# A change to a kernel

A Trainium2 kernel in raw Bass for eight cores. Each change is traced through the code before it is run; then its result is given, and at the end why.

## The inputs

From the reference program:

~~~python
D_MODEL = 1024
BATCH = 4
SEQ = 8192
DEPTH = 2
A_WIDTH = D_MODEL // 2
CONV_WIDTH = 3
B_WIDTH = D_MODEL // 2
POOL_WINDOWS = (2, 4, 8, 16)
B_GROUPS = len(POOL_WINDOWS)
B_GROUP_DIM = B_WIDTH // B_GROUPS
EVEN_IN = 4 * A_WIDTH + 2 * B_WIDTH
EVEN_MIX = A_WIDTH + B_WIDTH
C_WIDTH = D_MODEL
C_HEADS = 8
C_HEAD_DIM = C_WIDTH // C_HEADS
CHUNK = 128
ODD_IN = 3 * C_WIDTH
N_EVEN = (DEPTH + 1) // 2
N_ODD = DEPTH // 2
EPS = 1e-6
def setup_inputs(seed: int = 0) -> dict:
    key = jax.random.key(seed)
    ks = jax.random.split(key, 16)
    f32 = jnp.float32
    nrm = lambda k, shape, s: jax.random.normal(k, shape, f32) * s
    return {
        "x": nrm(ks[0], (BATCH, SEQ, D_MODEL), 1.0),
        "pre_norm": 1.0 + nrm(ks[1], (DEPTH, D_MODEL), 0.05),
        "post_norm": 1.0 + nrm(ks[2], (DEPTH, D_MODEL), 0.05),
        "even_w_in": nrm(ks[3], (N_EVEN, D_MODEL, EVEN_IN), D_MODEL ** -0.5),
        "even_conv_w": nrm(ks[4], (N_EVEN, CONV_WIDTH, A_WIDTH), CONV_WIDTH ** -0.5),
        "even_pool_w": nrm(ks[5], (N_EVEN, B_GROUPS, B_GROUP_DIM, B_GROUP_DIM), B_GROUP_DIM ** -0.5),
        "even_pool_scale": 1.0 + nrm(ks[6], (N_EVEN, B_WIDTH), 0.1),
        "even_w_out": nrm(ks[7], (N_EVEN, EVEN_MIX, D_MODEL), EVEN_MIX ** -0.5),
        "odd_w_in": nrm(ks[8], (N_ODD, D_MODEL, ODD_IN), D_MODEL ** -0.5),
        "odd_ln_g": 1.0 + nrm(ks[9], (N_ODD, C_WIDTH), 0.05),
        "odd_ln_b": nrm(ks[10], (N_ODD, C_WIDTH), 0.02),
        "odd_w_s": nrm(ks[11], (N_ODD, C_HEADS, CHUNK, CHUNK), CHUNK ** -0.5),
        "odd_b_s": 1.0 + nrm(ks[12], (N_ODD, C_HEADS, CHUNK), 0.1),
        "odd_w_out": nrm(ks[13], (N_ODD, C_WIDTH, D_MODEL), C_WIDTH ** -0.5),
    }
~~~

## The kernel

This version passes the check below. Parts that the changes do not touch are left out, as marked.

~~~python
import numpy as np
import concourse.bass as bass
import concourse.mybir as mybir
from concourse.bass_utils import run_bass_kernel_spmd
from contextlib import ExitStack
F32 = mybir.dt.float32
BF16 = mybir.dt.bfloat16
AF = mybir.ActivationFunctionType
ALU = mybir.AluOpType
NCORES = 8
D = 1024
T = 512
NT = 8
NB = 2 * NT
HAL = 16
EPS = 1e-6
NA = 115
NA2 = 256
RING = 6
def layer_of(k):
    return 0 if k < NT else 1
def _order():
    st = [("ldp", -1, 0), ("ldp", 0, 0), ("ldp", 0, 1), ("ldp", 0, 2), ("ldp", 0, 3), ("w0", 0, 0), ("w0", 0, 1),
          ("sq", -1, 0), ("var", -1, 0), ("pre", -1, 0), ("tr", -1, 0), ("w0", 0, 2)]
    for h in range(2):
        for u in (2 * h, 2 * h + 1):
            st += [("sq", 0, u)]
        st += [("var", 0, h), ("w0", 0, 3 + h)]
        for u in (2 * h, 2 * h + 1):
            st += [("pre", 0, u), ("tr", 0, u)]
    for k in range(NB):
        p, n = k - 1, k + 1
        last = n == NB
        def nxt(*kinds):
            return [] if last else [(kind, n, i) for kind, i in kinds]
        def prv(*kinds):
            return [] if p < 0 else [(kind, p, i) for kind, i in kinds]
        def prv0(*kinds):
            return prv(*kinds) if p >= 0 and layer_of(p) == 0 else []
        head = []
        if k >= 2:
# ... lines 42 to 46 left out
        mid1 = prv(("st", 0), ("ldr", 2))
        mid2 = prv(("st", 1), ("ldr", 3))
# ... lines 49 to 52 left out
        if k == 0:
            head = []
            mid1 = []
            mid2 = [("ldp", 1, 0), ("ldp", 1, 1), ("ldp", 1, 2), ("ldp", 1, 3)]
        if k == 1:
            head = [("ldr", 0, 0), ("ldr", 0, 1), ("ldp", 2, 0), ("ldp", 2, 1), ("ldp", 2, 2), ("ldp", 2, 3)]
        def out(u):
            return prv(("out", u), ("pvar", u))
        if layer_of(k) == 0:
            halo = [("A", -1, 0)] if k == 0 else []
            st += head
            if k == 0:
                st += [("plw", 0, 0), ("w0", 0, 5), ("w0", 0, 6)]
            st += halo + [("A", k, 0)] + nxt(("sq", 0), ("sq", 1)) * (k > 0) + prv0(("mix", 3))
            st += ([("B", -1, 0)] if k == 0 else []) + [("B", k, 0)]
            st += prv(("out", 0)) + [("mix", k, 0)] + nxt(("var", 0)) * (k > 0) + prv(("pvar", 0)) + [("conv", k, 0)]
            st += prv(("pst", 0)) + mid1
            if k == 0:
                st += [("w0", 0, 7), ("w0", 0, 8), ("w0", 0, 9)]
            st += ([("A", -1, 1)] if k == 0 else []) + [("A", k, 1)]
            st += (nxt(("pre", 0), ("pre", 1)) if k > 0 else []) + [("conv", k, 1)]
            st += prv(("out", 1), ("pvar", 1)) + (nxt(("sq", 2)) if k > 0 else []) + prv(("pst", 1)) + mid2
            if k == 0:
                st += [("w0", 0, 10), ("w0", 0, 11)]
# ... lines 77 to 95 left out
            st += prv(("out", 3), ("pvar", 3)) + nxt(("tr", 3)) * (k > 0) + [("conv", k, 3)] + prv(("pst", 3))
            st += nxt(("tr", 2), ("tr", 3)) * (k == 0)
            st += ([("B", -1, 3)] if k == 0 else []) + [("B", k, 3)]
            if k == 2:
                st += [("setup1", 2, 0), ("setup2", 2, 0), ("wv", 2, 0)]
            if k == NT - 1:
                st += [("wuz", k, 6), ("wuz", k, 7)]
        else:
            st += head
            st += [("V", k, 0), ("vn", k, 0)] + prv0(("mix", 3)) + nxt(("sq", 0))
            st += [("V", k, 1), ("vn", k, 1)] + nxt(("sq", 1))
            st += [("out", p, 0), ("pvar", p, 0)] + nxt(("var", 0)) + [("pst", p, 0)] + mid1
            if k == NT:
                st += [("wout1", k, 0)]
            st += [("V", k, 2), ("vn", k, 2)] + nxt(("pre", 0))
            st += [("V", k, 3), ("vn", k, 3)] + nxt(("pre", 1))
            st += [("out", p, 1), ("pvar", p, 1), ("pst", p, 1)] + mid2
            st += [("H", k, 0), ("S", k, 0), ("yh", k, 0)] + nxt(("tr", 0), ("sq", 2))
            st += [("S", k, 1), ("H", k, 1), ("yh", k, 1)] + nxt(("tr", 1), ("sq", 3))
            st += [("S", k, 2), ("H", k, 2), ("yh", k, 2)] + nxt(("var", 1))
            st += [("out", p, 2), ("pvar", p, 2)] + nxt(("pre", 2)) + [("pst", p, 2)] + mid3
            st += [("S", k, 3), ("H", k, 3), ("yh", k, 3)] + nxt(("pre", 3))
            st += [("S", k, 4), ("H", k, 4), ("yh", k, 4)] + nxt(("tr", 2))
            st += [("S", k, 5), ("H", k, 5), ("yh", k, 5)] + nxt(("tr", 3))
            st += [("out", p, 3), ("pvar", p, 3), ("pst", p, 3)]
            st += [("S", k, 6), ("H", k, 6), ("yh", k, 6)]
            st += [("S", k, 7), ("H", k, 7), ("yh", k, 7)]
    k = NB - 1
    st += [("st", k - 1, 3), ("ldr", k, 2), ("ldr", k, 3)]
    for u in range(4):
        st += [("out", k, u), ("pvar", k, u), ("pst", k, u), ("st", k, u)]
    return st
ORDER = _order()
def _numbered(kinds):
    return {s: n + 1 for n, s in enumerate(s for s in ORDER if s[0] in kinds)}
def build_nc():
    TOK = NT * T
    nc = bass.Bass("TRN2", target_bir_lowering=False, dynamic_dma_scratch_size=4096)
    dt = nc.dram_tensor
    x_d = dt("x", [TOK, D], F32, kind="ExternalInput").ap()
# ... lines 136 to 149 left out
    with es:
        def sb(name, shape, dtype):
            return es.enter_context(nc.sbuf_tensor(name, shape, dtype))
        def ps(name, shape, dtype):
            return es.enter_context(nc.psum_tensor(name, shape, dtype))
        def sem(name):
            return es.enter_context(nc.semaphore(name))
# ... lines 157 to 176 left out
        vbuf = sb("vbuf", [128, 4, D], BF16)
        tmpo = [sb(f"tmpo{i}", [128, D], F32) for i in range(2)]
        gpo = sb("gpo_sb", [128, 2, D], F32)
# ... lines 180 to 184 left out
        plw = sb("plw_bf", [128, 4, 128], BF16)
        identb = sb("identb", [128, 128], BF16)
        small = sb("small", [128, 288], F32)
        psG = [ps(f"psG{i}", [128, 2 * 512], F32) for i in range(3)]
        psO = ps("psO", [128, D], F32)
# ... lines 190 to 195 left out
        s_wv = sem("wv_in")
        s_wz = [sem(f"wz{h}_in") for h in range(8)]
        s_ones, s_zero, s_rcnt, s_ident, s_masked, s_rows, s_cterm = [
            sem(n) for n in ("ones_done", "zeroed", "rcnt_done", "ident_done", "masked", "rowsums", "cterm_done")]
        p_tr, p_ch, p_mix, p_v, p_sv, p_out = [
            sem(n) for n in ("pe_tr", "pe_chunk", "pe_mix", "pe_v", "pe_sv", "pe_out")]
        a_sq, a_xs, a_xa, a_za, a_xp, a_zp, a_vn, a_zh, a_po = [
            sem(n) for n in ("act_sq", "act_xs", "act_xa", "act_za", "act_xp", "act_zp", "act_vn", "act_zh", "act_po")]
        d_var, d_xs, d_hT, d_halo, d_h, d_g, d_c1, d_c2, d_xh, d_sum, d_pool, d_edge, d_yb, d_bn, d_agg, d_lnv, \
            d_nm, d_sv, d_uz, d_pv, d_to = [
                sem(n) for n in ("dve_var", "dve_xs", "dve_hT", "dve_halo", "dve_h", "dve_g", "dve_c1", "dve_c2",
                                 "dve_xh", "dve_sum", "dve_pool", "dve_edge", "dve_yb", "dve_bn", "dve_agg",
                                 "dve_lnv", "dve_nm", "dve_sv", "dve_uz", "dve_pv", "dve_to")]
        g_r, g_c0, g_ya, g_lr, g_yh, g_pr, g_add = [
            sem(n) for n in ("pool_r", "pool_c0", "pool_ya", "pool_lr", "pool_yh", "pool_pr", "pool_add")]
        block = es.enter_context(nc.Block())
        cwc = lambda j, i: cst[:, 16 + j * 3 + i:17 + j * 3 + i]
        pscl = lambda j: cst[:, 28 + j:29 + j]
        lngc = lambda h: cst[:, 32 + h:33 + h]
        lnbc = lambda h: cst[:, 40 + h:41 + h]
        neghalf = lambda n: cst[:, 112:112 + n]
        rcnt = lambda g: small[:, 224 + g * 16:240 + g * 16]
        identf = cst2[:, 0:128]
# ... lines 219 to 222 left out
        c_ss = lambda k, a, b: col(k, a, b)
        c_r = lambda k, a, b: col(k, 8 + a, 8 + b)
        c_var = lambda k, a, b: col(k, 4 + a, 4 + b)
        c_pss = lambda k, u: col(k, 12 + u, 13 + u)
        c_pv = lambda k, u: col(k, 16 + u, 17 + u)
        c_pr = lambda k, u: col(k, 20 + u, 21 + u)
        c_ln = lambda k, u, a, b: col(k, 24 + u * 20 + a, 24 + u * 20 + b)
        nSq, nVar, nPre, nTr, nA, nB, nV, nH, nS, nOut, nSt = [
            _numbered((kind,)) for kind in ("sq", "var", "pre", "tr", "A", "B", "V", "H", "S", "out", "st")]
        realA = {s: n + 1 for n, s in enumerate(s for s in ORDER if s[0] == "A" and s[1] >= 0)}
        realB = {s: n + 1 for n, s in enumerate(s for s in ORDER if s[0] == "B" and s[1] >= 0)}
        nXs = nSq
        parts = {"A": ("xa", "gc", "za", "gb"), "B": ("xp", "zp"), "mix": ("m",), "V": ("v0", "v1"), "H": ("z", "u"),
                 "S": ("s",), "tr": ("t",), "setup1": ("r0", "r1")}
        units, nCh = [], {}
        for s in ORDER:
            for part in (("ha",) if s[0] == "A" and s[1] < 0 else ("xp",) if s[0] == "B" and s[1] < 0
                         else parts.get(s[0], ())):
                units.append((s, part))
                if s[0] in ("A", "B", "H"):
                    nCh[s, part] = len(nCh) + 1
        number = {q: n for n, q in enumerate(units)}
        def bank(s, part):
            n = number[s, part] % 6
            return psG[n // 2][:, (n % 2) * 512:(n % 2 + 1) * 512]
        uses = [s for s in ORDER if s[0] in ("ldp", "ldr")]
        use = {s: n for n, s in enumerate(uses)}
        row = lambda kind, k, u: ring[use[kind, k, u] % RING]
        loaded = lambda kind, k, u: (s_ld[use[kind, k, u] % RING], 16 * (use[kind, k, u] // RING + 1))
        stored, out_of = {}, [0] * RING
        for s in ORDER:
            if s[0] == "st":
                r = use["ldr", s[1], s[2]] % RING
                out_of[r] += 1
                stored[s] = (s_st[r], 16 * out_of[r])
        def pso(k, u):
            return psO[:, :] if k < NB - 1 or u == 0 else psG[u - 1][:, :]
        @block.sync
        def _(e):
            e.dma_start(out=cst[:, :], in_=cst_d[:, :]).then_inc(s_cst, 16)
            e.dma_start(out=cst2[:, :], in_=cst2_d[:, :]).then_inc(s_id, 16)
            def ring_free(s):
                n = use[s] - RING
                if n < 0:
                    return
                kind, k, u = uses[n]
                if kind == "ldp":
                    e.wait_ge(a_xs, nPre["pre", k, u])
                    e.wait_ge(d_xs, nPre["pre", k, u])
                else:
                    e.wait_ge(*stored["st", k, u])
            for s in ORDER:
                kind, k, u = s
                if kind in ("ldp", "ldr"):
                    ti = max(k, 0) % NT
                    rows = HAL if k < 0 else 128
                    src = xh_d if k < 0 else (x_d if layer_of(k) == 0 else x1_d)[ti * T + u * 128:ti * T + u * 128 + 128, :]
                    ring_free(s)
                    if layer_of(k) == 1:
                        e.wait_ge(*stored["st", k - NT, u])
                    if k == 1 and kind == "ldp" and u == 0:
                        e.wait_ge(s_w0[4], 16)
                    if k == 1 and kind == "ldp" and u == 2:
                        e.wait_ge(s_w0[6], 16)
                    e.dma_start(out=row(kind, k, u)[0:rows, :], in_=src).then_inc(loaded(kind, k, u)[0], 16)
                    if s == ("ldp", 1, 3):
                        e.dma_start(out=gpo[:, :, :], in_=gpo_d.rearrange("p (l d) -> p l d", l=2)).then_inc(s_gpo, 16)
                    if s == ("ldp", 2, 3):
                        e.dma_start(out=wm, in_=wst_d[:, :]).then_inc(s_wst, 16)
                        e.dma_start(out=cterm[:, :, :], in_=bsb_d.rearrange("p (h t) -> p h t", h=8)).then_inc(s_bsb, 16)
                elif kind == "st":
                    ti = k % NT
                    dst = (x1_d if layer_of(k) == 0 else out_d)[ti * T + u * 128:ti * T + u * 128 + 128, :]
                    e.wait_ge(g_add, nOut["out", k, u])
                    e.dma_start(out=dst, in_=row("ldr", k, u)[:, :]).then_inc(stored[s][0], 16)
            for r in range(RING):
                e.wait_ge(s_st[r], 16 * out_of[r])
        @block.tensor
        def _(e):
            def bank_free(s, part):
                n = number[s, part] - 6
                if n >= 0:
                    released(*units[n])
            def released(q, part):
                if part == "ha" or part == "gc":
                    e.wait_ge(d_h, nA[q])
                elif part == "xa":
                    e.wait_ge(a_xa, nA[q])
                elif part == "za":
                    e.wait_ge(a_za, realA[q])
                elif part == "gb":
                    e.wait_ge(d_g, realA[q])
                elif part == "xp":
                    e.wait_ge(a_xp, nB[q])
                elif part == "zp":
                    e.wait_ge(a_zp, realB[q])
                elif part == "m":
                    e.wait_ge(d_yb, realB["B", q[1], q[2]])
                elif part == "v0":
                    e.wait_ge(a_vn, 2 * nV[q] - 1)
                elif part == "v1":
                    e.wait_ge(a_vn, 2 * nV[q])
                elif part == "z":
                    e.wait_ge(a_zh, nH[q])
                elif part == "u":
                    e.wait_ge(d_uz, nH[q])
                elif part == "s":
                    e.wait_ge(d_sv, nS[q])
                elif part == "t":
                    e.wait_ge(d_hT, nTr[q])
                elif part == "r0":
                    e.wait_ge(s_cterm, 4)
                elif part == "r1":
                    e.wait_ge(s_cterm, 8)
            def chunk(slot, dst, rhs):
                for dk in range(8):
                    i = e.matmul(out=dst, lhsT=Win[:, slot, dk, :], rhs=rhs[:, dk, :], start=(dk == 0), stop=(dk == 7))
                return i
            e.wait_ge(s_ident, 1)
            for s in ORDER:
                kind, k, j = s
                if kind == "tr":
                    rows = HAL if k < 0 else 128
                    xi = xs[(nXs["sq", k, j] - 1) % 4]
                    dst = bank(s, "t").bitcast(BF16)
                    e.wait_ge(a_xs, nPre["pre", k, j])
                    e.wait_ge(d_xs, nPre["pre", k, j])
                    bank_free(s, "t")
                    for dk in range(8):
# ... lines 352 to 354 left out
                elif kind in ("A", "B") and k < 0:
                    e.wait_ge(d_hT, nTr["tr", -1, 0])
                    if kind == "A":
                        bank_free(s, "ha")
# ... lines 359 to 365 left out
                elif kind in ("A", "B"):
                    if j == 0 and kind == "A":
                        e.wait_ge(d_hT, nTr["tr", k, 3])
                    for i, part in enumerate(parts[kind]):
                        if k == 0 and i % 2 == 0:
# ... lines 371 to 381 left out
                elif kind == "V":
                    e.wait_ge(d_hT, nTr["tr", k, 3])
                    if nV[s] == 1:
                        e.wait_ge(s_wv, 64)
# ... lines 386 to 405 left out
                elif kind == "setup1":
                    e.wait_ge(s_ones, 1)
                    e.wait_ge(s_masked, 1)
                    for half in range(2):
                        bank_free(s, f"r{half}")
                        e.matmul(out=bank(s, f"r{half}"), lhsT=onesf[:, :], rhs=wm[:, half * 512:(half + 1) * 512],
                                 start=True, stop=True).then_inc(s_rows, 1)
                elif kind == "out":
                    l = layer_of(k)
                    if k == NB - 1 and j > 0:
                        for b in (2 * j - 2, 2 * j - 1):
                            released(*units[max(n for n in range(len(units)) if n % 6 == b)])
                    elif nOut[s] > 1:
                        e.wait_ge(d_to, nOut[s] - 1)
                    if l == 0:
                        e.wait_ge(g_ya, realA["A", k, 3])
                        e.wait_ge(d_yb, realB["B", k, 3])
                    else:
                        e.wait_ge(g_yh, nH["H", k, 7])
                    if k in (0, NT):
                        e.wait_ge(s_wo[l], 64)
                    for eh in range(2):
                        for ck in range(8):
                            i = e.matmul(out=pso(k, j)[:, eh * 512:(eh + 1) * 512],
                                         lhsT=yT[par(k)][:, ck, j * 128:(j + 1) * 128],
                                         rhs=Wout[l][:, ck, eh * 512:(eh + 1) * 512], start=(ck == 0), stop=(ck == 7))
                    i.then_inc(p_out, 1)
        @block.scalar
        def _(e):
            e.wait_ge(s_zero, 1)
            for s in ORDER:
                kind, k, j = s
                if kind == "sq":
                    rows = HAL if k < 0 else 128
                    e.wait_ge(*loaded("ldp", k, j))
                    if nXs[s] > 4:
                        e.wait_ge(p_tr, nXs[s] - 4)
                    e.activation(out=xs[(nXs[s] - 1) % 4][0:rows, :], in_=row("ldp", k, j)[0:rows, :], func=AF.Square,
                                 accum_out=c_ss(k, j, j + 1)[0:rows, :]).then_inc(a_sq, 1)
                elif kind == "pre":
                    rows = HAL if k < 0 else 128
                    e.wait_ge(g_r, nVar["var", k, j // 2])
                    e.activation(out=xs[(nXs["sq", k, j] - 1) % 4][0:rows, 0:512], in_=row("ldp", k, j)[0:rows, 0:512],
                                 func=AF.Copy, scale=c_r(k, j, j + 1)[0:rows, :]).then_inc(a_xs, 1)
                elif kind == "A" and k < 0:
                    e.wait_ge(p_ch, nCh[s, "ha"])
                    if nA[s] > 2:
                        e.wait_ge(d_h, nA[s] - 2)
                    e.activation(out=tmpa[nA[s] % 2][:, 0:2], in_=bank(s, "ha")[:, HAL - 2:HAL],
                                 func=AF.Copy).then_inc(a_xa, 1)
                elif kind == "A":
                    e.wait_ge(p_ch, nCh[s, "xa"])
                    if nA[s] > 2:
                        e.wait_ge(d_h, nA[s] - 2)
                    e.activation(out=tmpa[nA[s] % 2][:, :], in_=bank(s, "xa"), func=AF.Copy).then_inc(a_xa, 1)
                    e.wait_ge(p_ch, nCh[s, "za"])
                    if realA[s] > 2:
                        e.wait_ge(g_ya, realA[s] - 2)
                    e.activation(out=tmps[realA[s] % 2][:, :], in_=bank(s, "za"), func=AF.Silu).then_inc(a_za, 1)
                elif kind == "B" and k < 0:
                    e.wait_ge(p_ch, nCh[s, "xp"])
                    e.activation(out=xpbuf[j][:, 0:HAL], in_=bank(s, "xp")[:, 0:HAL], func=AF.Copy).then_inc(a_xp, 1)
                elif kind == "B":
                    e.wait_ge(p_ch, nCh[s, "xp"])
                    if k > 0:
                        e.wait_ge(d_xh, realB["B", k - 1, j])
                    e.activation(out=xpbuf[j][:, HAL:HAL + T], in_=bank(s, "xp"), func=AF.Copy).then_inc(a_xp, 1)
                    e.wait_ge(p_ch, nCh[s, "zp"])
                    if realB[s] > 2:
                        e.wait_ge(d_yb, realB[s] - 2)
                    e.activation(out=tmpz[realB[s] % 2][:, :], in_=bank(s, "zp"), func=AF.Silu).then_inc(a_zp, 1)
                elif kind == "vn":
                    e.wait_ge(d_nm, nV["V", k, j])
                    if k > NT:
                        e.wait_ge(p_sv, nS["S", k - 1, 7])
# ... lines 481 to 484 left out
                elif kind == "H":
                    e.wait_ge(p_ch, nCh[s, "z"])
                    if nH[s] > 2:
                        e.wait_ge(g_yh, nH[s] - 2)
                    else:
                        e.wait_ge(g_ya, len(realA))
                    e.activation(out=tmph[nH[s] % 2][:, :], in_=bank(s, "z"), func=AF.Silu).then_inc(a_zh, 1)
                elif kind == "out":
                    e.wait_ge(p_out, nOut[s])
                    if nOut[s] > 2:
                        e.wait_ge(g_add, nOut[s] - 2)
                    e.activation(out=tmpo[nOut[s] % 2][:, :], in_=pso(k, j), func=AF.Square,
                                 accum_out=c_pss(k, j)).then_inc(a_po, 1)
        @block.vector
        def _(e):
            nSum = 0
            e.wait_ge(s_cst, 16)
            e.wait_ge(s_zero, 1)
            e.reciprocal(out=small[:, 224:288], in_=cst[:, 48:112]).then_inc(s_rcnt, 1)
            e.wait_ge(s_id, 16)
            e.tensor_copy(out=identb[:, :], in_=identf).then_inc(s_ident, 1)
            for s in ORDER:
                kind, k, j = s
                l = layer_of(k)
                if kind == "var":
                    n = 1 if k < 0 else 2
                    e.wait_ge(a_sq, nSq["sq", k, 2 * j + n - 1])
                    e.tensor_scalar(out=c_var(k, 2 * j, 2 * j + n), in0=c_ss(k, 2 * j, 2 * j + n), scalar1=1.0 / D,
                                    scalar2=EPS, op0=ALU.mult, op1=ALU.add).then_inc(d_var, 1)
                elif kind == "pre":
                    rows = HAL if k < 0 else 128
                    e.wait_ge(g_r, nVar["var", k, j // 2])
                    e.tensor_scalar(out=xs[(nXs["sq", k, j] - 1) % 4][0:rows, 512:1024],
                                    in0=row("ldp", k, j)[0:rows, 512:1024], scalar1=c_r(k, j, j + 1)[0:rows, :],
                                    scalar2=None, op0=ALU.mult).then_inc(d_xs, 1)
                elif kind == "tr":
                    rows = HAL if k < 0 else 128
                    dst = hTh[:, :, :] if k < 0 else hT[par(k)][:, :, j * 128:j * 128 + rows]
                    e.wait_ge(p_tr, nTr[s])
                    src = bank(s, "t").bitcast(BF16)
                    e.tensor_tensor(out=dst, in0=src.rearrange("p (k t) -> p k t", k=8)[:, :, 0:rows],
                                    in1=cst[:, l * 8:(l + 1) * 8].unsqueeze(2).to_broadcast([128, 8, rows]),
                                    op=ALU.mult).then_inc(d_hT, 1)
                elif kind == "A" and k < 0:
                    e.wait_ge(a_xa, nA[s])
                    e.tensor_tensor(out=hbuf[j][:, 0:2], in0=bank(s, "ha")[:, 2 * HAL - 2:2 * HAL],
                                    in1=tmpa[nA[s] % 2][:, 0:2], op=ALU.mult).then_inc(d_h, 1)
                elif kind == "A":
                    b = realA[s] % 2
# ... lines 534 to 539 left out
                    e.tensor_tensor(out=hbuf[j][:, 2:2 + T], in0=bank(s, "gc"), in1=tmpa[nA[s] % 2][:, :],
                                    op=ALU.mult).then_inc(d_h, 1)
                    e.wait_ge(a_za, realA[s])
                    e.wait_ge(p_ch, nCh[s, "gb"])
                    e.tensor_tensor(out=tmps[b][:, :], in0=bank(s, "gb"), in1=tmps[b][:, :],
                                    op=ALU.mult).then_inc(d_g, 1)
                elif kind == "conv":
                    a = ("A", k, j)
# ... lines 548 to 550 left out
                    e.scalar_tensor_tensor(out=tmpc[b][:, :], in0=hbuf[j][:, 1:1 + T], scalar=cwc(j, 1),
                                           in1=tmpc[b][:, :], op0=ALU.mult, op1=ALU.add).then_inc(d_c1, 1)
                    e.wait_ge(d_c1, realA[a])
                    e.scalar_tensor_tensor(out=tmpc[b][:, :], in0=hbuf[j][:, 2:2 + T], scalar=cwc(j, 2),
                                           in1=tmpc[b][:, :], op0=ALU.mult, op1=ALU.add).then_inc(d_c2, 1)
                    e.tensor_copy(out=hbuf[j][:, 0:2], in_=hbuf[j][:, T:T + 2]).then_inc(d_halo, 1)
                elif kind == "B" and k >= 0:
# ... lines 558 to 564 left out
                    while ws < w:
# ... lines 566 to 569 left out
                        e.tensor_tensor(out=dst[:, lo:hi], in0=src[:, lo:hi], in1=src[:, lo - ws:hi - ws],
                                        op=ALU.add).then_inc(d_sum, 1)
                        nSum += 1
                        src, ws, n = dst, 2 * ws, n + 1
# ... lines 574 to 579 left out
                    if k == 0:
                        t16 = edge[:, j * HAL:(j + 1) * HAL]
                        e.wait_ge(s_rcnt, 1)
                        e.tensor_tensor(out=t16, in0=src[:, HAL:2 * HAL], in1=rcnt(j), op=ALU.mult).then_inc(d_edge, 1)
                        e.wait_ge(d_edge, 2 * j + 1)
                        e.wait_ge(d_pool, realB[s])
# ... lines 586 to 588 left out
                elif kind == "mix":
# ... lines 590 to 592 left out
                    if k >= 2:
                        e.wait_ge(p_out, nOut["out", k - 2, 3])
                    e.scalar_tensor_tensor(out=yT[par(k)][:, 4 + j, :], in0=bank(s, "m"), scalar=pscl(j),
                                           in1=tmpz[n % 2][:, :], op0=ALU.mult, op1=ALU.mult).then_inc(d_yb, 1)
                elif kind == "V":
                    for eh in range(2):
# ... lines 599 to 603 left out
                    e.tensor_scalar(out=c_ln(k, j, 14, 15), in0=c_ln(k, j, 13, 14), scalar1=1.0, scalar2=EPS,
                                    op0=ALU.mult, op1=ALU.add).then_inc(d_lnv, 1)
                elif kind == "vn":
                    e.wait_ge(g_lr, nV["V", k, j])
                    e.scalar_tensor_tensor(out=c_ln(k, j, 16, 17), in0=c_ln(k, j, 12, 13), scalar=-1.0,
                                           in1=c_ln(k, j, 15, 16), op0=ALU.mult, op1=ALU.mult).then_inc(d_nm, 1)
                elif kind == "H":
                    b = nH[s] % 2
                    e.wait_ge(p_ch, nCh[s, "u"])
                    e.wait_ge(a_zh, nH[s])
                    e.tensor_tensor(out=tmph[b][:, :], in0=bank(s, "u"), in1=tmph[b][:, :],
                                    op=ALU.mult).then_inc(d_uz, 1)
                elif kind == "S":
                    b = nS[s] % 2
# ... lines 618 to 622 left out
                    e.scalar_tensor_tensor(out=tmpv[b][:, :].rearrange("p (c t) -> p c t", c=4),
                                           in0=bank(s, "s").rearrange("p (c t) -> p c t", c=4), scalar=lngc(j),
                                           in1=cterm[:, j, :].unsqueeze(1).to_broadcast([128, 4, 128]), op0=ALU.mult,
                                           op1=ALU.add).then_inc(d_sv, 1)
                elif kind == "mask":
                    wmh = wm.rearrange("p (h t) -> p h t", h=8)
                    e.wait_ge(s_wst, 16)
                    e.tensor_tensor(out=wmh, in0=wmh, in1=maskv.unsqueeze(1).to_broadcast([128, 8, 128]),
                                    op=ALU.mult).then_inc(s_masked, 1)
                    e.wait_ge(s_masked, 1)
                    e.tensor_copy(out=wsT[:, :, :], in_=wmh).then_inc(s_masked, 1)
                elif kind == "setup2":
                    e.wait_ge(s_bsb, 16)
                    for h in range(8):
                        e.wait_ge(s_rows, 1 + h // 4)
                        rs = bank(("setup1", 2, 0), f"r{h // 4}")
                        e.scalar_tensor_tensor(out=cterm[:, h, :], in0=rs[:, (h % 4) * 128:(h % 4 + 1) * 128],
                                               scalar=lnbc(h), in1=cterm[:, h, :], op0=ALU.mult,
                                               op1=ALU.add).then_inc(s_cterm, 1)
                elif kind == "pvar":
                    n = nOut["out", k, j]
                    e.wait_ge(a_po, n)
                    e.tensor_scalar(out=c_pv(k, j), in0=c_pss(k, j), scalar1=1.0 / D, scalar2=EPS, op0=ALU.mult,
                                    op1=ALU.add).then_inc(d_pv, 1)
                elif kind == "pst":
                    n = nOut["out", k, j]
                    e.wait_ge(g_pr, n)
                    if n == 1:
                        e.wait_ge(s_gpo, 16)
                    e.scalar_tensor_tensor(out=tmpo[n % 2][:, :], in0=pso(k, j), scalar=c_pr(k, j), in1=gpo[:, l, :],
                                           op0=ALU.mult, op1=ALU.mult).then_inc(d_to, 1)
        @block.gpsimd
        def _(e):
            e.memset(ap=small[:, 0:224], constant=0.0).then_inc(s_zero, 1)
            for s in ORDER:
                kind, k, j = s
                if kind == "w0":
                    e.dma_start(out=Win[:, 2 * j:2 * j + 2, :, :], in_=win0_d[2 * j:2 * j + 2, :, :, :].rearrange(
                        "s p k n -> p s k n")).then_inc(s_w0[j], 16)
                elif kind == "plw":
                    e.dma_start(out=plw[:, :, :], in_=plw_d[:, :, :]).then_inc(s_plw, 16)
                    e.memset(ap=onesf[:, :], constant=1.0).then_inc(s_ones, 1)
                elif kind == "var":
                    if k < 0:
                        e.wait_ge(s_cst, 16)
                    n = 1 if k < 0 else 2
                    e.wait_ge(d_var, nVar[s])
                    e.tensor_tensor(out=c_r(k, 2 * j, 2 * j + n), in0=c_var(k, 2 * j, 2 * j + n), in1=neghalf(n),
                                    op=ALU.pow).then_inc(g_r, 1)
                elif kind == "A" and k >= 0:
                    b = realA[s] % 2
                    e.wait_ge(d_h, nA[s])
                    if realA[s] > 2:
                        e.wait_ge(g_ya, realA[s] - 2)
                    e.tensor_scalar(out=tmpc[b][:, :], in0=hbuf[j][:, 0:T], scalar1=cwc(j, 0), scalar2=0.0,
                                    op0=ALU.mult, op1=ALU.add).then_inc(g_c0, 1)
                elif kind == "conv":
                    n = realA["A", k, j]
                    e.wait_ge(d_c2, n)
                    e.wait_ge(d_g, n)
                    if k >= 2:
                        e.wait_ge(p_out, nOut["out", k - 2, 3])
                    e.tensor_tensor(out=yT[par(k)][:, j, :], in0=tmpc[n % 2][:, :], in1=tmps[n % 2][:, :],
                                    op=ALU.mult).then_inc(g_ya, 1)
                elif kind == "V":
                    e.wait_ge(d_lnv, nV[s])
                    e.tensor_tensor(out=c_ln(k, j, 15, 16), in0=c_ln(k, j, 14, 15), in1=neghalf(1),
                                    op=ALU.pow).then_inc(g_lr, 1)
                elif kind == "yh":
                    n = nH["H", k, j]
                    e.wait_ge(d_sv, n)
                    e.wait_ge(d_uz, n)
                    e.wait_ge(p_out, nOut["out", k - 2, 3])
                    e.tensor_tensor(out=yT[par(k)][:, j, :], in0=tmpv[n % 2][:, :], in1=tmph[n % 2][:, :],
                                    op=ALU.mult).then_inc(g_yh, 1)
                elif kind == "pvar":
                    n = nOut["out", k, j]
                    e.wait_ge(d_pv, n)
                    e.tensor_tensor(out=c_pr(k, j), in0=c_pv(k, j), in1=neghalf(1), op=ALU.pow).then_inc(g_pr, 1)
                elif kind == "pst":
                    n = nOut["out", k, j]
                    x_in = row("ldr", k, j)
                    e.wait_ge(*loaded("ldr", k, j))
                    e.wait_ge(d_to, n)
                    e.tensor_tensor(out=x_in[:, :], in0=x_in[:, :], in1=tmpo[n % 2][:, :], op=ALU.add).then_inc(g_add, 1)
                elif kind == "wout0":
                    for q in range(4):
                        e.dma_start(out=Wout0[:, 2 * q:2 * q + 2, :],
                                    in_=wout_d[0][q * 256:(q + 1) * 256, :].rearrange(
# ... lines 712 to 724 left out
                elif kind == "wout1":
                    e.wait_ge(p_ch, nCh[("B", NT - 1, 3), "zp"])
                    for q in range(4):
                        e.dma_start(out=Wout[1][:, 2 * q:2 * q + 2, :],
# ... lines 729 to 745 left out
def _host_consts2():
    c = np.zeros((128, NA2), np.float32)
    c[:, 0:128] = np.eye(128, dtype=np.float32)
    s = np.arange(128)
    c[:, 128:256] = (s[:, None] <= s[None, :]).astype(np.float32)
    return c
def _chunks(w, order):
    c = w.reshape(8, 128, w.shape[1] // 128, 128).transpose(2, 1, 0, 3)
    return np.ascontiguousarray(c[order])
_NC_CACHE = {}
def kernel(**inputs):
# ... lines 757 to 761 left out
    TOK = NT * T
    gpo = np.ascontiguousarray(np.broadcast_to(a["post_norm"].reshape(1, 2 * D), (128, 2 * D)))
    bsb = np.ascontiguousarray(np.broadcast_to(a["odd_b_s"][0].reshape(1, D), (128, D)))
    wst = np.ascontiguousarray(a["odd_w_s"][0].transpose(2, 0, 1).reshape(128, D))
    plw = np.ascontiguousarray(a["even_pool_w"][0].transpose(1, 0, 2))
# ... lines 767 to 771 left out
        lo = c * TOK
# ... lines 773 to 790 left out
~~~

## The check

Each version is built for the chip and then run in the instruction-level simulator with its race detector on. The run must end, and the outputs must be finite and agree with the reference within bounds. A version can fail by a data race, a semaphore race, a deadlock, NaN or inf, wrong values, a read of memory that it has not written, or a refusal by the build. The simulator fills memory that was never written with NaN and refuses most reads of bytes that still belong to an earlier tile.

## Change 1, to the kernel above

~~~diff
--- before.py
+++ after.py
@@ -20,14 +20,14 @@
 def layer_of(k):
     return 0 if k < NT else 1
 def _order():
-    st = [("ldp", -1, 0), ("ldp", 0, 0), ("ldp", 0, 1), ("ldp", 0, 2), ("ldp", 0, 3), ("w0", 0, 0), ("w0", 0, 1),
-          ("sq", -1, 0), ("var", -1, 0), ("pre", -1, 0), ("tr", -1, 0), ("w0", 0, 2)]
-    for h in range(2):
-        for u in (2 * h, 2 * h + 1):
-            st += [("sq", 0, u)]
-        st += [("var", 0, h), ("w0", 0, 3 + h)]
-        for u in (2 * h, 2 * h + 1):
-            st += [("pre", 0, u), ("tr", 0, u)]
+    st = [("ldp", -1, 0), ("ldp", 0, 0), ("ldp", 0, 1), ("ldp", 0, 2), ("ldp", 0, 3), ("w0", 0, 0),
+          ("sq", -1, 0), ("var", -1, 0), ("pre", -1, 0), ("tr", -1, 0)]
+    for u in range(4):
+        st += [("sq", 0, u), ("var", 0, u)]
+        if u > 0:
+            st += [("tr", 0, u - 1)]
+        st += [("pre", 0, u)]
+    st += [("plw", 0, 0), ("w0", 0, 1), ("w0", 0, 2), ("tr", 0, 3), ("w0", 0, 3), ("w0", 0, 4)]
     for k in range(NB):
         p, n = k - 1, k + 1
         last = n == NB
@@ -62,7 +62,7 @@
             halo = [("A", -1, 0)] if k == 0 else []
             st += head
             if k == 0:
-                st += [("plw", 0, 0), ("w0", 0, 5), ("w0", 0, 6)]
+                st += [("w0", 0, 5), ("w0", 0, 6)]
             st += halo + [("A", k, 0)] + nxt(("sq", 0), ("sq", 1)) * (k > 0) + prv0(("mix", 3))
             st += ([("B", -1, 0)] if k == 0 else []) + [("B", k, 0)]
             st += prv(("out", 0)) + [("mix", k, 0)] + nxt(("var", 0)) * (k > 0) + prv(("pvar", 0)) + [("conv", k, 0)]
@@ -102,28 +102,29 @@
                 st += [("wuz", k, 6), ("wuz", k, 7)]
         else:
             st += head
-            st += [("V", k, 0), ("vn", k, 0)] + prv0(("mix", 3)) + nxt(("sq", 0))
-            st += [("V", k, 1), ("vn", k, 1)] + nxt(("sq", 1))
-            st += [("out", p, 0), ("pvar", p, 0)] + nxt(("var", 0)) + [("pst", p, 0)] + mid1
+            st += [("V", k, 0), ("vn", k, 0)] + nxt(("sq", 0))
+            st += [("V", k, 1), ("vn", k, 1)] + prv0(("mix", 3)) + nxt(("sq", 1))
+            late = k == NT
+            out0 = [("out", p, 0), ("pvar", p, 0)] + nxt(("var", 0)) + [("pst", p, 0)] + mid1
+            out1 = [("out", p, 1), ("pvar", p, 1), ("pst", p, 1)] + mid2
+            st += out0 * (not late) + [("V", k, 2), ("vn", k, 2)] + out0 * late + nxt(("pre", 0))
+            st += [("V", k, 3), ("vn", k, 3)] + nxt(("pre", 1)) + out1 * (not late)
+            st += [("H", k, 0)] + out1 * late + [("S", k, 0), ("yh", k, 0)] + nxt(("tr", 0), ("sq", 2))
+            st += [("S", k, 1), ("H", k, 1), ("yh", k, 1)] + nxt(("tr", 1), ("sq", 3))
+            st += [("S", k, 2), ("H", k, 2), ("yh", k, 2)] + nxt(("var", 1))
             if k == NT:
                 st += [("wout1", k, 0)]
-            st += [("V", k, 2), ("vn", k, 2)] + nxt(("pre", 0))
-            st += [("V", k, 3), ("vn", k, 3)] + nxt(("pre", 1))
-            st += [("out", p, 1), ("pvar", p, 1), ("pst", p, 1)] + mid2
-            st += [("H", k, 0), ("S", k, 0), ("yh", k, 0)] + nxt(("tr", 0), ("sq", 2))
-            st += [("S", k, 1), ("H", k, 1), ("yh", k, 1)] + nxt(("tr", 1), ("sq", 3))
-            st += [("S", k, 2), ("H", k, 2), ("yh", k, 2)] + nxt(("var", 1))
             st += [("out", p, 2), ("pvar", p, 2)] + nxt(("pre", 2)) + [("pst", p, 2)] + mid3
             st += [("S", k, 3), ("H", k, 3), ("yh", k, 3)] + nxt(("pre", 3))
             st += [("S", k, 4), ("H", k, 4), ("yh", k, 4)] + nxt(("tr", 2))
             st += [("S", k, 5), ("H", k, 5), ("yh", k, 5)] + nxt(("tr", 3))
-            st += [("out", p, 3), ("pvar", p, 3), ("pst", p, 3)]
+            st += [("out", p, 3), ("pvar", p, 3), ("pst", p, 3)] * (not last)
             st += [("S", k, 6), ("H", k, 6), ("yh", k, 6)]
             st += [("S", k, 7), ("H", k, 7), ("yh", k, 7)]
     k = NB - 1
-    st += [("st", k - 1, 3), ("ldr", k, 2), ("ldr", k, 3)]
+    st += [("out", k - 1, 3), ("pvar", k - 1, 3), ("pst", k - 1, 3), ("st", k - 1, 3), ("ldr", k, 2), ("ldr", k, 3)]
     for u in range(4):
-        st += [("out", k, u), ("pvar", k, u), ("pst", k, u), ("st", k, u)]
+        st += [("out", k, u), ("pvar", k, u), ("pg", k, u), ("pst", k, u), ("st", k, u)]
     return st
 ORDER = _order()
 def _numbered(kinds):
@@ -202,10 +203,10 @@
         a_sq, a_xs, a_xa, a_za, a_xp, a_zp, a_vn, a_zh, a_po = [
             sem(n) for n in ("act_sq", "act_xs", "act_xa", "act_za", "act_xp", "act_zp", "act_vn", "act_zh", "act_po")]
         d_var, d_xs, d_hT, d_halo, d_h, d_g, d_c1, d_c2, d_xh, d_sum, d_pool, d_edge, d_yb, d_bn, d_agg, d_lnv, \
-            d_nm, d_sv, d_uz, d_pv, d_to = [
+            d_nm, d_sv, d_uz, d_pv, d_to, d_pg = [
                 sem(n) for n in ("dve_var", "dve_xs", "dve_hT", "dve_halo", "dve_h", "dve_g", "dve_c1", "dve_c2",
                                  "dve_xh", "dve_sum", "dve_pool", "dve_edge", "dve_yb", "dve_bn", "dve_agg",
-                                 "dve_lnv", "dve_nm", "dve_sv", "dve_uz", "dve_pv", "dve_to")]
+                                 "dve_lnv", "dve_nm", "dve_sv", "dve_uz", "dve_pv", "dve_to", "dve_pg")]
         g_r, g_c0, g_ya, g_lr, g_yh, g_pr, g_add = [
             sem(n) for n in ("pool_r", "pool_c0", "pool_ya", "pool_lr", "pool_yh", "pool_pr", "pool_add")]
         block = es.enter_context(nc.Block())
@@ -232,6 +233,8 @@
         realA = {s: n + 1 for n, s in enumerate(s for s in ORDER if s[0] == "A" and s[1] >= 0)}
         realB = {s: n + 1 for n, s in enumerate(s for s in ORDER if s[0] == "B" and s[1] >= 0)}
         nXs = nSq
+        vcols = lambda k, j: (0, 1) if k < 0 else (j, j + 1) if k == 0 else (2 * j, 2 * j + 2)
+        var_of = lambda k, u: ("var", k, u if k == 0 else u // 2)
         parts = {"A": ("xa", "gc", "za", "gb"), "B": ("xp", "zp"), "mix": ("m",), "V": ("v0", "v1"), "H": ("z", "u"),
                  "S": ("s",), "tr": ("t",), "setup1": ("r0", "r1")}
         units, nCh = [], {}
@@ -256,7 +259,7 @@
                 out_of[r] += 1
                 stored[s] = (s_st[r], 16 * out_of[r])
         def pso(k, u):
-            return psO[:, :] if k < NB - 1 or u == 0 else psG[u - 1][:, :]
+            return psO[:, :] if k < NB - 1 or u == 3 else psG[u][:, :]
         @block.sync
         def _(e):
             e.dma_start(out=cst[:, :], in_=cst_d[:, :]).then_inc(s_cst, 16)
@@ -293,7 +296,10 @@
                 elif kind == "st":
                     ti = k % NT
                     dst = (x1_d if layer_of(k) == 0 else out_d)[ti * T + u * 128:ti * T + u * 128 + 128, :]
-                    e.wait_ge(g_add, nOut["out", k, u])
+                    if k < NB - 1:
+                        e.wait_ge(g_add, nOut["out", k, u])
+                    else:
+                        e.wait_ge(d_to, nOut["out", k, u])
                     e.dma_start(out=dst, in_=row("ldr", k, u)[:, :]).then_inc(stored[s][0], 16)
             for r in range(RING):
                 e.wait_ge(s_st[r], 16 * out_of[r])
@@ -412,11 +418,11 @@
                                  start=True, stop=True).then_inc(s_rows, 1)
                 elif kind == "out":
                     l = layer_of(k)
-                    if k == NB - 1 and j > 0:
-                        for b in (2 * j - 2, 2 * j - 1):
+                    if k == NB - 1 and j < 3:
+                        for b in (2 * j, 2 * j + 1):
                             released(*units[max(n for n in range(len(units)) if n % 6 == b)])
                     elif nOut[s] > 1:
-                        e.wait_ge(d_to, nOut[s] - 1)
+                        e.wait_ge(d_to, nOut["out", NB - 2, 3] if k == NB - 1 else nOut[s] - 1)
                     if l == 0:
                         e.wait_ge(g_ya, realA["A", k, 3])
                         e.wait_ge(d_yb, realB["B", k, 3])
@@ -444,7 +450,7 @@
                                  accum_out=c_ss(k, j, j + 1)[0:rows, :]).then_inc(a_sq, 1)
                 elif kind == "pre":
                     rows = HAL if k < 0 else 128
-                    e.wait_ge(g_r, nVar["var", k, j // 2])
+                    e.wait_ge(g_r, nVar[var_of(k, j)])
                     e.activation(out=xs[(nXs["sq", k, j] - 1) % 4][0:rows, 0:512], in_=row("ldp", k, j)[0:rows, 0:512],
                                  func=AF.Copy, scale=c_r(k, j, j + 1)[0:rows, :]).then_inc(a_xs, 1)
                 elif kind == "A" and k < 0:
@@ -491,6 +497,10 @@
                     e.activation(out=tmph[nH[s] % 2][:, :], in_=bank(s, "z"), func=AF.Silu).then_inc(a_zh, 1)
                 elif kind == "out":
                     e.wait_ge(p_out, nOut[s])
+                    if k == NB - 1:
+                        e.activation(out=vbuf[:, j, :], in_=pso(k, j), func=AF.Square,
+                                     accum_out=c_pss(k, j)).then_inc(a_po, 1)
+                        continue
                     if nOut[s] > 2:
                         e.wait_ge(g_add, nOut[s] - 2)
                     e.activation(out=tmpo[nOut[s] % 2][:, :], in_=pso(k, j), func=AF.Square,
@@ -507,13 +517,13 @@
                 kind, k, j = s
                 l = layer_of(k)
                 if kind == "var":
-                    n = 1 if k < 0 else 2
-                    e.wait_ge(a_sq, nSq["sq", k, 2 * j + n - 1])
-                    e.tensor_scalar(out=c_var(k, 2 * j, 2 * j + n), in0=c_ss(k, 2 * j, 2 * j + n), scalar1=1.0 / D,
-                                    scalar2=EPS, op0=ALU.mult, op1=ALU.add).then_inc(d_var, 1)
+                    lo, hi = vcols(k, j)
+                    e.wait_ge(a_sq, nSq["sq", k, hi - 1])
+                    e.tensor_scalar(out=c_var(k, lo, hi), in0=c_ss(k, lo, hi), scalar1=1.0 / D, scalar2=EPS, op0=ALU.mult,
+                                    op1=ALU.add).then_inc(d_var, 1)
                 elif kind == "pre":
                     rows = HAL if k < 0 else 128
-                    e.wait_ge(g_r, nVar["var", k, j // 2])
+                    e.wait_ge(g_r, nVar[var_of(k, j)])
                     e.tensor_scalar(out=xs[(nXs["sq", k, j] - 1) % 4][0:rows, 512:1024],
                                     in0=row("ldp", k, j)[0:rows, 512:1024], scalar1=c_r(k, j, j + 1)[0:rows, :],
                                     scalar2=None, op0=ALU.mult).then_inc(d_xs, 1)
@@ -644,6 +654,23 @@
                     e.wait_ge(a_po, n)
                     e.tensor_scalar(out=c_pv(k, j), in0=c_pss(k, j), scalar1=1.0 / D, scalar2=EPS, op0=ALU.mult,
                                     op1=ALU.add).then_inc(d_pv, 1)
+                elif kind == "pg":
+                    n = nOut["out", k, j]
+                    e.wait_ge(a_po, n)
+                    if j < 2:
+                        e.wait_ge(g_add, n - 2)
+                    else:
+                        e.wait_ge(d_to, n - 2)
+                    e.tensor_tensor(out=tmpo[n % 2][:, :], in0=pso(k, j), in1=gpo[:, l, :],
+                                    op=ALU.mult).then_inc(d_pg, 1)
+                elif kind == "pst" and k == NB - 1:
+                    n = nOut["out", k, j]
+                    x_in = row("ldr", k, j)
+                    e.wait_ge(*loaded("ldr", k, j))
+                    e.wait_ge(d_pg, j + 1)
+                    e.wait_ge(g_pr, n)
+                    e.scalar_tensor_tensor(out=x_in[:, :], in0=tmpo[n % 2][:, :], scalar=c_pr(k, j), in1=x_in[:, :],
+                                           op0=ALU.mult, op1=ALU.add).then_inc(d_to, 1)
                 elif kind == "pst":
                     n = nOut["out", k, j]
                     e.wait_ge(g_pr, n)
@@ -657,6 +684,10 @@
             for s in ORDER:
                 kind, k, j = s
                 if kind == "w0":
+                    if j == 1:
+                        e.wait_ge(*loaded("ldp", 0, 2))
+                    if j == 2:
+                        e.wait_ge(*loaded("ldp", 0, 3))
                     e.dma_start(out=Win[:, 2 * j:2 * j + 2, :, :], in_=win0_d[2 * j:2 * j + 2, :, :, :].rearrange(
                         "s p k n -> p s k n")).then_inc(s_w0[j], 16)
                 elif kind == "plw":
@@ -665,9 +696,9 @@
                 elif kind == "var":
                     if k < 0:
                         e.wait_ge(s_cst, 16)
-                    n = 1 if k < 0 else 2
+                    lo, hi = vcols(k, j)
                     e.wait_ge(d_var, nVar[s])
-                    e.tensor_tensor(out=c_r(k, 2 * j, 2 * j + n), in0=c_var(k, 2 * j, 2 * j + n), in1=neghalf(n),
+                    e.tensor_tensor(out=c_r(k, lo, hi), in0=c_var(k, lo, hi), in1=neghalf(hi - lo),
                                     op=ALU.pow).then_inc(g_r, 1)
                 elif kind == "A" and k >= 0:
                     b = realA[s] % 2
@@ -699,7 +730,7 @@
                     n = nOut["out", k, j]
                     e.wait_ge(d_pv, n)
                     e.tensor_tensor(out=c_pr(k, j), in0=c_pv(k, j), in1=neghalf(1), op=ALU.pow).then_inc(g_pr, 1)
-                elif kind == "pst":
+                elif kind == "pst" and k < NB - 1:
                     n = nOut["out", k, j]
                     x_in = row("ldr", k, j)
                     e.wait_ge(*loaded("ldr", k, j))
~~~

### Trace

1. The diff, in order.
   - `_order` prologue: statistics go one unit at a time, `tr` lags by one unit, and `plw` and `w0` 1..4 move to the end.
   - The k=0 head loses `plw`.
   - Layer 1: `mix 3` moves after V1. At k=NT, `out0` goes after V2 and `out1` after H0. `wout1` moves after `yh` 2. `out(14,3)` moves to the tail, and there is a new kind `pg`.
   - New semaphore `d_pg`, and new helpers `vcols` and `var_of`.
   - `pso`: tile 15 uses psG[u] for u=0..2 and psO for u=3.
   - The `st` waits, the PE `out` waits and the ACT `out` destination (`vbuf`) change for tile 15.
   - DVE `var`, `pg` and the last `pst` are new or changed. Pool `w0` gains waits, its `var` columns change, and its `pst` stops before tile 15.

2. Does each statistic still have its producer? `nVar`: (-1,0)=1, (0,0..3)=2..5, then two per tile. `vcols(0,3)` = (3,4), so DVE waits for `sq(0,3)` and writes c_var column 7. Pool writes c_r column 11 using `neghalf(1)`. `pre(0,3)` waits for g_r 5. For k=1, j=1, `vcols` gives (2,4) and the wait is on `sq(1,3)`, as before. `var_of(-1,0)` is ("var",-1,0). Pool writing c_r(0,1) while ACT reads c_r(0,0) touches different bytes. Every consumer goes through `var_of`, so no old key ("var",0,u//2) remains in the printed lines.

3. Could the prologue cycle? ACT: sq0, pre0, sq1, pre1, sq2, pre2, sq3, pre3. DVE: var0, pre0, var1, tr0, pre1, var2, tr1, and so on. `sq(0,3)` is nXs 5 and waits for p_tr 1, which is `tr(-1)`, already fed by `pre(-1)`. `tr(0,0)` needs only pre0. Pool's vars precede its new load waits. The units are still tr -1, then tr 0..3, so banks 0..4 are unchanged. Every wait points to something earlier in ORDER.

4. Can Pool's `loaded("ldp",0,2)` be met by a different increment? Uses: ldp -1 = 0, (0,0..3) = 1..4. The waits are on s_ld[3] and s_ld[4], each at 16. The next DMA on s_ld[3] is use 9, `ldr(0,0)`, following ldp(1,0..3) = 5..8. Before ldp(1,0), sync waits `s_w0[4]` ≥ 16, and Pool issues that DMA only after both new waits. The second increment is therefore ordered after them. These loads are uses below 6, with no ring wait, so Pool is not held in a cycle.

5. `plw` and `onesf` are now written earlier. Their readers, mix and setup1, still wait for their own semaphores where printed (`s_ones` for setup1). The allocation lines around `onesf` are left out, so an alias there cannot be examined.

6. Tile k=8: V0, V1, mix(7,3), V2, out(7,0), V3, H0, out(7,1), S0. `out(7,0)` waits d_yb for B(7,3), and mix(7,3) comes before it on both PE and DVE. If V0.v0 is unit b, then m is b+4, V2.v0 is b+5, and V2.v1 is b+6, which waits for V0.v0 through a_vn from vn0. vn0 does not depend on mix. `number` comes from ORDER, so PE, ACT and DVE agree on the banks.

7. `var(9,0)` sits in out0, which precedes `pre(9,0)` in the late form and follows sq(9,0) and sq(9,1). H(8,0) before out(7,1): ACT waits `g_ya` 32, and conv(7,3) is earlier on Pool. tmph does not meet tmpo. For k>8 the sequence is what it was. Some waits inside the S and vn bodies are left out, and their order relative to H is unchanged.

8. `wout1` later: `e.wait_ge(p_ch, nCh[("B", NT - 1, 3), "zp"])` is satisfied long before. The first reader, out(8,0), waits `s_wo[1]` 64 during tile 9. Pool gets there after yh(8,2), which needs out(6,3), d_sv and d_uz but no Wout[1]. No cycle forms.

9. Tail numbers: out(14,3)=60 and out(15,0..3)=61..64. yT of tile 14 is read late while yh(15) fills the other parity, and yh(15) waits for out(13,3). st(14,3) follows pst(14,3). The final ring uses, if the omitted lines place ldr(15,0..1) before the tail, are freed by earlier stores. That placement is not printed, but the relative order of loads and stores is unchanged.

10. PSUM for tile 15. `pso` gives psG[0], psG[1] and psG[2] for u=0..2, and PE waits on banks 2j and 2j+1. The last six units are S6.s, H6.z, H6.u, S7.s, H7.z and H7.u, and the releases a_zh, d_uz and d_sv cover them. In addition, out waits g_yh for H(15,7). For j=3 the `elif` waits d_to 60, after pst(14,3) has read psO; ACT's read precedes that through a_po, pvar and g_pr. Later d_to values 61.. come from the same engine in order, so the wait at 60 cannot pass early.

11. Does ACT's write to `vbuf[:, j, :]` hit a live read? The S matmuls read vbuf. ACT waits p_out 61, attached to a matmul after S7. The Trainium skill's TensorE page says matmuls complete in program order. The value path orders it too: the d_sv wait in yh(15,7) gates g_yh, which PE waits for before out(15,0). The destination is [128,1024] bf16, a legal SBUF operand; ScalarE's accumulator sums fp32 results.

12. `pg`: in0 is psG or psO, in1 is gpo in SBUF. That is one PSUM tensor input, within the limit the skill's PSUM page gives VectorE. `a_po` n orders it behind ACT's read of the same banks, which would otherwise collide. gpo was awaited on DVE at n==1.

13. tmpo reuse. n=61 takes tmpo[1] after g_add 59; n=62 takes tmpo[0] after g_add 60, the total Pool now reaches. n=63 waits d_to 61, which is pst(15,0) having read tmpo[1]; n=64 waits d_to 62. ACT no longer writes tmpo for tile 15. Could any wait ask g_add above 60? `st` switches to d_to for tile 15, and ACT skips its wait with `continue`, so none does.

14. Last `pst`: it waits for the load, d_pg j+1 (1..4, one per pg) and g_pr n. It computes tmpo·c_pr + x_in in place, the same residual formula. The d_pg wait covers the same-engine read after write that the skill's VectorE page warns about. The store waits d_to n before reading the row. `pg` has no branch on PE, ACT, Pool or sync, so it is passed over there.

15. Weighing: no open wait or unordered pair was found in the printed lines. The riskiest new access is pg writing tmpo and reading tile 15's PSUM, closed by `a_po` with `g_add, n - 2` or `d_to, n - 2`. Next is ACT's scratch in vbuf, closed by p_out. The remaining doubt is in omitted ordering and aliasing lines. The forecast is a pass.

Verdict before the run: it passes the check (chance of passing: 86 in 100).

### Result

The version passed the check. It also gave the right result on a Trainium2 chip.

## Why change 1 passed

A near version failed with a data race:

~~~text
PsumBankConflict: PSUM bank conflict (core 0): DVE READ(psG0) and the earlier Activation READ(psG0) both use PSUM bank 0, partitions 0-31, and nothing orders them: the earlier instruction is Activation instruction #455 and engine DVE is only synchronized with Activation instructions through #454.
Prior Instruction I-7818 : ACT Activation out=[dt.bfloat16@vbuf_set:[[4096, 128], [1, 1024]], dt.float32@small_set+124:[[288, 128], [1, 1]]] in=[dt.float32@psG0_set:[[1024, 128], [1, 1024]], 0, 1, 0] func=ActivationFunctionType.Square  update:S[act_po]++1
[cut]
~~~

From that version to this one:

~~~diff
--- before.py
+++ after.py
@@ -105,9 +105,10 @@
             st += [("V", k, 0), ("vn", k, 0)] + nxt(("sq", 0))
             st += [("V", k, 1), ("vn", k, 1)] + prv0(("mix", 3)) + nxt(("sq", 1))
-            st += [("out", p, 0), ("pvar", p, 0)] + nxt(("var", 0)) + [("pst", p, 0)] + mid1
-            st += [("V", k, 2), ("vn", k, 2)] + nxt(("pre", 0))
-            st += [("V", k, 3), ("vn", k, 3)] + nxt(("pre", 1))
-            st += [("out", p, 1), ("pvar", p, 1), ("pst", p, 1)] + mid2
-            st += [("H", k, 0), ("S", k, 0), ("yh", k, 0)] + nxt(("tr", 0), ("sq", 2))
+            late = k == NT
+            out0 = [("out", p, 0), ("pvar", p, 0)] + nxt(("var", 0)) + [("pst", p, 0)] + mid1
+            out1 = [("out", p, 1), ("pvar", p, 1), ("pst", p, 1)] + mid2
+            st += out0 * (not late) + [("V", k, 2), ("vn", k, 2)] + out0 * late + nxt(("pre", 0))
+            st += [("V", k, 3), ("vn", k, 3)] + nxt(("pre", 1)) + out1 * (not late)
+            st += [("H", k, 0)] + out1 * late + [("S", k, 0), ("yh", k, 0)] + nxt(("tr", 0), ("sq", 2))
             st += [("S", k, 1), ("H", k, 1), ("yh", k, 1)] + nxt(("tr", 1), ("sq", 3))
             st += [("S", k, 2), ("H", k, 2), ("yh", k, 2)] + nxt(("var", 1))
@@ -124,5 +125,5 @@
     st += [("out", k - 1, 3), ("pvar", k - 1, 3), ("pst", k - 1, 3), ("st", k - 1, 3), ("ldr", k, 2), ("ldr", k, 3)]
     for u in range(4):
-        st += [("out", k, u), ("pg", k, u), ("pvar", k, u), ("pst", k, u), ("st", k, u)]
+        st += [("out", k, u), ("pvar", k, u), ("pg", k, u), ("pst", k, u), ("st", k, u)]
     return st
 ORDER = _order()
@@ -656,5 +657,5 @@
                 elif kind == "pg":
                     n = nOut["out", k, j]
-                    e.wait_ge(p_out, n)
+                    e.wait_ge(a_po, n)
                     if j < 2:
                         e.wait_ge(g_add, n - 2)
~~~

The weakest place is tile 15's new `pg`. It reads `pso(k, j)` for the gain product, while ACT reads the same PSUM banks for the `Square` that fills `c_pss`. Both follow the same matmuls, so the PE semaphore alone leaves two reads by different engines on one bank unordered.

The near version had exactly that. Its `pg` waited `e.wait_ge(p_out, n)` and stood before `pvar` in ORDER, so DVE had not yet met any `a_po` wait for that unit. The message names the pair: the DVE READ of psG0 and ACT's READ, whose out is `vbuf_set` and whose update is `act_po`, in bank 0, with DVE synchronized only through #454 while the read is #455.

Here `pg` waits `e.wait_ge(a_po, n)`, and `pvar`, now ahead of it, waits for the same count. ACT's increment rides on the `Square` itself, so its read is complete before DVE starts. The rule comes from the message and from the Trainium skill's PSUM page, which counts reads against reads as collisions within one bank and quadrant. The later `pst` reads `tmpo` and the ring row, not PSUM, so no second overlap arises.

The trace in hindsight. The forecast was right. Step 12 decided it: it names ACT's read of the same banks and closes it with `a_po`. Recounted: outs 60 and 61 to 64, `g_add` never asked above 60, `d_pg` 1 to 4, `nVar` 2 to 5, and load uses 0 to 8 and 9 all hold. The six last units and their releases hold too. No step misleads the forecast, but step 7's "For k>8 the sequence is what it was" is too wide: at k=15 `out(14,3)`, its `pvar` and its `pst` move to the tail, as steps 1 and 9 say. Steps 5, 7 and 9 leaned on left-out lines (the allocation near `onesf`, the `S` and `vn` bodies, the placement of `ldr(15,0..1)`); the check's pass settles those doubts for the simulator, and the chip run gave the right result.

To carry over. When a change adds a VectorE read of a PSUM tile that ScalarE also reads, check that one waits for the other to complete; a wait on the matmul orders neither reader against the other.
